# A change to a kernel

A Trainium2 kernel in Tile. Each change is traced through the code before it is run; then its result is given, and at the end why.

## The inputs

From the reference program:

~~~python
D_MODEL = 1024
BATCH = 1
SEQ = 256
DEPTH = 4
N_MIXERS = 3
D_FF = 2816
EPS = 1e-6
GDN_HEADS = 8
GDN_DK = 128
GDN_DV = 128
GDN_CONV = 4
GDN_CHUNK = 64
SC_WIDTH = 3
NSA_HEADS = 16
NSA_KV_HEADS = 4
NSA_GROUP = NSA_HEADS // NSA_KV_HEADS
NSA_DH = 64
CMP_BLOCK = 32
CMP_STRIDE = 16
CMP_HIDDEN = 256
SLC_BLOCK = 64
SLC_TOPK = 16
N_LOCAL = 2
WINDOW = 512
NSA_Q_BLOCK = 32
ROPE_THETA = 10000.0
NEG = -1e30
FORCE = 1e9
N_GDN = (DEPTH + 2) // 3
N_SC = (DEPTH + 1) // 3
N_NSA = DEPTH // 3
kernel_name = "hybrid_gdn_shortconv_nsa_macaron"
~~~

The reference program's inputs, by name, type and shape:

~~~text
x: float32 [1, 256, 1024]
positions: int32 [1, 256]
ffn_norm: float32 [4, 2, 1024]
ffn_w_gate_up: float32 [4, 2, 1024, 5632]
ffn_w_down: float32 [4, 2, 2816, 1024]
mixer_norm: float32 [4, 1024]
gdn_w_in: float32 [2, 1024, 4112]
gdn_conv_w: float32 [2, 4, 3072]
gdn_A_log: float32 [2, 8]
gdn_dt_bias: float32 [2, 8]
gdn_out_norm: float32 [2, 128]
gdn_w_out: float32 [2, 1024, 1024]
sc_w_in: float32 [1, 1024, 3072]
sc_conv_w: float32 [1, 3, 1024]
sc_w_out: float32 [1, 1024, 1024]
nsa_w_in: float32 [1, 1024, 2608]
nsa_q_norm: float32 [1, 64]
nsa_k_norm: float32 [1, 3, 64]
nsa_cmp_pe: float32 [1, 2, 32, 64]
nsa_cmp_w1: float32 [1, 2, 2048, 256]
nsa_cmp_b1: float32 [1, 2, 256]
nsa_cmp_w2: float32 [1, 2, 256, 64]
nsa_cmp_b2: float32 [1, 2, 64]
nsa_w_out: float32 [1, 1024, 1024]
~~~

## The kernel

This version passes the check below. Parts that the changes do not touch are left out, as marked.

~~~python
from contextlib import ExitStack
import concourse.bass as bass
import concourse.tile as tile
from concourse import mybir
from concourse._compat import with_exitstack
F32 = mybir.dt.float32
F32R = mybir.dt.float32r
BF16 = mybir.dt.bfloat16
I32 = mybir.dt.int32
AF = mybir.ActivationFunctionType
OP = mybir.AluOpType
AX = mybir.AxisListType
D = 1024
S = 256
DFF = 2816
KT = D // 128
FT = DFF // 128
EPS = 1e-6
ROPE_THETA = 10000.0
PI, TWO_PI = 3.1415925, 6.283185307179586
TWO_PI_PARTS = (6.28125, 0.0019350051879882812, 3.0199159819e-07)
ROUND = 12582912.0
GELU = 0.7978845608028654
class Weights:
    ROOM, LOADS = 6, 4
    def __init__(self, tc, ctx):
        self.nc = tc.nc
        self.raw_pool = ctx.enter_context(tc.tile_pool(name="raw", bufs=self.LOADS))
        self.part_pool = ctx.enter_context(tc.tile_pool(name="parts", bufs=self.ROOM))
        self.srcs, self.halves, self.last, self.kept = [], [], {}, set()
        self.raw, self.parts = {}, {}
        self.loaded = self.high = self.low = self.retired = self.freed = 0
    def add(self, srcs, halves):
        first, piece = len(self.srcs), len(self.halves) // 2
        self.srcs += srcs
        for n, view in halves:
            self.last[first + n] = len(self.halves)
            self.halves.append((first + n, view))
        return list(range(piece, len(self.halves) // 2))
    def keep(self, srcs):
        first = len(self.srcs)
        self.srcs += srcs
        self.kept.update(range(first, len(self.srcs)))
        return list(range(first, len(self.srcs)))
    def plain(self, c):
        return self.raw[c]
    def release(self, c):
        self.kept.remove(c)
        self.last[c] = -1
        self.free()
    def free(self):
        while self.freed < self.loaded and self.freed not in self.kept and self.last[self.freed] < self.low:
            self.freed += 1
        self.load()
    @staticmethod
    def view(t, dims):
        n = 1
        for d in dims:
            n *= d
        names = "abc"[:len(dims)]
        return t[:, :n].rearrange(f"p ({' '.join(names)}) -> p {' '.join(names)}", **dict(zip(names, dims)))
    def load(self):
        while self.loaded < min(self.freed + self.LOADS, len(self.srcs)):
            src = self.srcs[self.loaded]
            raw = self.view(self.raw_pool.tile([128, 2048], F32, name="raw"), src.shape[1:])
            if len(src.shape) == 4:
                for b in range(src.shape[2]):
                    self.nc.sync.dma_start(raw[:, :, b], src[:, :, b])
            else:
                self.nc.sync.dma_start(raw, src)
            self.raw[self.loaded] = raw
            self.loaded += 1
    def half(self, g):
        c, view = self.halves[g]
        return view(self.raw[c])
    def hi(self):
        g = self.high
        if g >= len(self.halves) or g >= self.retired + self.ROOM or self.halves[g][0] >= self.loaded:
            return
        raw = self.half(g)
        self.parts[g] = [self.view(self.part_pool.tile([128, 1024], F32R, name=x), raw.shape[1:])
                         for x in ("whi", "wlo")]
        self.nc.scalar.activation(self.parts[g][0], raw, AF.Copy)
        self.high += 1
    def lo(self, engine=None):
        g = self.low
        if g >= self.high:
            return
        (engine or self.nc.vector).tensor_sub(self.parts[g][1], self.half(g), self.parts[g][0])
        self.low += 1
        self.free()
    def ahead(self, i):
        while self.high < min(2 * i + 2, len(self.halves), self.retired + self.ROOM):
            before = self.high
            self.hi()
            self.lo()
            if self.high == before:
                break
        while self.low < self.high:
            self.lo()
    def use(self, i):
        assert 2 * i + 2 <= min(len(self.halves), self.retired + self.ROOM)
        self.ahead(i)
        assert self.low >= 2 * i + 2
    def retire(self, i):
        self.retired = 2 * i + 2
    def part(self, i, k):
        n = self.parts[2 * i][0].shape[1]
        return [x[:, k % n] for x in self.parts[2 * i + k // n]]
@with_exitstack
def kernel_body(ctx, tc, plan, a, out):
    nc = tc.nc
    ctx.enter_context(tc.manual_schedule())
    const = ctx.enter_context(tc.tile_pool(name="const", bufs=1))
    big = ctx.enter_context(tc.tile_pool(name="big", bufs=1))
    work = ctx.enter_context(tc.tile_pool(name="work", bufs=2))
    psum = ctx.enter_context(tc.tile_pool(name="psum", bufs=1, space=bass.MemoryType.PSUM))
    W = Weights(tc, ctx)
    def bank(tag="acc"):
        return psum.tile([128, 512], F32, name=tag, tag=tag, bufs=4)
    def mid():
        return bank("mid")
    def b8(dt, name, shape=(KT, S)):
        return big.tile([128, *shape], dt, name=name, tag="b8", bufs=10)
    def t2(name, shape=(2, S), dt=F32):
        return work.tile([128, *shape], dt, name=name, tag="t2", bufs=8)
    def add_pairs(w):
        w = w.rearrange("(k p) (t n) -> p k t n", p=128, t=2)
        ids = []
        for c in range(0, w.shape[3], 256):
            ids += W.add([w[:, h:h + 4, :, c:c + 256] for h in (0, 4)],
                         [(h, lambda r, s=s: r[:, :, :, s * 128:(s + 1) * 128]) for s in range(2) for h in range(2)])
        return ids
    def add_rows(w, rows):
        w = w.rearrange("(k p) n -> p k n", p=128)
        ids = []
        for c in range(0, rows // 128, 2):
            ids += W.add([w[:, c:c + 2]], [(0, lambda r, s=s: r[:, s:s + 1]) for s in range(2)])
        return ids
    def add_cols(w, c0, n):
        w = w.rearrange("(k p) n -> p k n", p=128)
        ids = []
        for c in range(c0, c0 + n, 512):
            ids += W.add([w[:, h:h + 4, c:c + 512] for h in (0, 4)],
                         [(h, lambda r, s=s: r[:, :, s * 256:(s + 1) * 256]) for s in range(2) for h in range(2)])
        return ids
    def add_wide(w, c):
        w = w.rearrange("(k p) n -> p k n", p=128)
        return W.add([w[:, h:h + 4, c:c + 512] for h in (0, 4)],
                     [(h, lambda r, s=s: r[:, 2 * s:2 * s + 2]) for h in range(2) for s in range(2)])
    steps = []
    for kind, layer, i in plan:
        if kind == "ffn":
            steps.append((add_pairs(a["ffn_w_gate_up"][layer, i]), add_rows(a["ffn_w_down"][layer, i], DFF)))
        if kind == "gdn":
            w = a["gdn_w_in"][i]
            steps.append((add_pairs(w[:, :2 * D]), add_pairs(w[:, 2 * D:4 * D]), add_rows(a["gdn_w_out"][i], D)))
        if kind == "nsa":
            w = a["nsa_w_in"][i]
            w1 = a["nsa_cmp_w1"][i].rearrange("s (h m p) n -> s h p m n", h=2, p=128)
            steps.append((add_wide(w, 1536), add_cols(w, 1024, 512), add_wide(w, 2048), W.keep([w1[0, 0], w1[0, 1]]),
                          add_wide(w, 0), W.keep([w1[1, 0], w1[1, 1]]), add_wide(w, 512),
                          add_rows(a["nsa_w_out"][i], D)))
        if kind == "sc":
            w = a["sc_w_in"][i]
            steps.append((add_pairs(w[:, D:]), add_cols(w, 0, D), add_rows(a["sc_w_out"][i], D)))
    W.load()
    ij = const.tile([128, 128], I32, name="ij")
    nc.gpsimd.iota(ij, pattern=[[1, 128]], base=0, channel_multiplier=-1)
    ident = const.tile([128, 128], F32, name="ident")
    nc.vector.tensor_scalar(ident, ij, 0.0, None, op0=OP.is_equal)
    ones = const.tile([128, 128], F32, name="ones")
    nc.vector.memset(ones, 1.0)
    neghalf = const.tile([128, 16], F32, name="neghalf")
    nc.vector.memset(neghalf, -0.5)
    x = const.tile([128, KT, S], F32, name="x")
    xin = b8(F32, "xin", (2, D))
# ... lines 178 to 181 left out
    p = bank()
    nc.tensor.transpose(p[:, :96], norm_rows, ident[:96, :96])
    norms = const.tile([128, 96], F32, name="norms")
    nc.vector.tensor_copy(norms, p[:, :96])
    for k in range(0, KT, 2):
        p = bank().rearrange("p (k t) -> p k t", k=2)
        for kk in range(2):
            for t in range(2):
                nc.tensor.transpose(p[:, kk, t * 128:(t + 1) * 128],
                                    xin[:, t, (k + kk) * 128:(k + kk + 1) * 128], ident)
        nc.vector.tensor_copy(x[:, k:k + 2], p)
    class Normed:
        pass
    def norm_start():
        n = Normed()
        n.hi, n.lo = b8(F32R, "xhi"), b8(F32R, "xlo")
        n.sq = b8(F32, "sq")
        return n
    def norm_hi(n, k, col):
        for kk in (k, k + 1):
            nc.scalar.activation(n.hi[:, kk], x[:, kk], AF.Copy, scale=norms[:, col + kk:col + kk + 1])
        nc.scalar.activation(n.sq[:, k:k + 2], x[:, k:k + 2], AF.Square)
    def norm_lo(n, k, col):
        for kk in (k, k + 1):
            nc.vector.scalar_tensor_tensor(n.lo[:, kk], x[:, kk], norms[:, col + kk:col + kk + 1], n.hi[:, kk],
                                           op0=OP.mult, op1=OP.subtract)
    def norm_squares(n):
        for m in (4, 2, 1):
            nc.vector.tensor_add(n.sq[:, :m], n.sq[:, :m], n.sq[:, m:2 * m])
    def norm_sums(n):
        p = bank()
        for t in range(2):
            nc.tensor.matmul(p[:, t:t + 1], n.sq[:, 0, t * 128:(t + 1) * 128], ones[:, :1], start=True, stop=True)
        n.r = work.tile([128, 2], F32, name="rcol")
        nc.vector.tensor_scalar(n.r, p[:, :2], 1.0 / D, EPS, op0=OP.mult, op1=OP.add)
        nc.gpsimd.tensor_tensor(n.r, n.r, neghalf[:, :2], op=OP.pow)
    def norm_rows(n):
        dg = t2("dg", (2, 128))
        for t in range(2):
            nc.vector.tensor_scalar(dg[:, t], ident, n.r[:, t:t + 1], None, op0=OP.mult)
        p = bank()[:, :S]
        nc.tensor.matmul(p, ones, dg, start=True, stop=True)
        W.lo()
        n.rb = work.tile([128, S], F32, name="rb")
        nc.vector.tensor_copy(n.rb, p)
    def mm3(o, w, x, first, last):
        nc.tensor.matmul(o, w[0], x[0], start=first, stop=False, skip_group_check=True)
        nc.tensor.matmul(o, w[0], x[1], start=False, stop=False, skip_group_check=True)
        nc.tensor.matmul(o, w[1], x[0], start=False, stop=last, skip_group_check=True)
    def pair(tag="acc"):
        return bank(tag).rearrange("p (s t) -> p s t", s=2)
    def rest(steps):
        while True:
            try:
                next(steps)
            except StopIteration as end:
                return end.value
    def add_rows_steps(pieces, inputs, ktiles, scale, next_col):
        outs = [pair("mid") for _ in range(4)]
        nn = None
# ... lines 242 to 268 left out
    def add_rows_out(*args):
        return rest(add_rows_steps(*args))
    def two_cols(j, acc, ks, n):
        for k in ks:
            hi, lo = W.part(j, k)
            if len(hi.shape) == 2:
                hi, lo = (v.rearrange("p (s c) -> p s c", s=2) for v in (hi, lo))
            for s in range(2):
                mm3(acc[:, s], (hi[:, s], lo[:, s]), (n.hi[:, k], n.lo[:, k]), k == 0 and s == 0, k == KT - 1)
    def dense(j, n, between=None):
        acc = pair()
        W.use(j)
        two_cols(j, acc, range(4), n)
        if between:
            between()
        two_cols(j, acc, range(4, KT), n)
        W.retire(j)
        return acc
    def two_first(pieces, n):
        accs = [dense(pieces[0], n), pair()]
        W.use(pieces[1])
# ... lines 290 to 300 left out
        return accs
    def ffn(pieces, n, next_col, loads):
        gu, dn = pieces
        hh, hl = [], []
# ... lines 305 to 323 left out
        accs = two_first(gu, n)
# ... lines 325 to 332 left out
    sc_taps = const.tile([128, 24], F32, name="sc_taps")
    def sc_consts():
        sc_rows = t2("sc_rows", (128,))[:24]
        nc.gpsimd.dma_start(sc_rows, a["sc_conv_w"].rearrange("l w (k p) -> (l w k) p", p=128))
        p = bank()
        nc.tensor.transpose(p[:, :24], sc_rows, ident[:24, :24])
        nc.vector.tensor_copy(sc_taps, p[:, :24])
    def sc(pieces, n, next_col):
        cx, bs, outs = pieces
# ... lines 342 to 359 left out
        accs = two_first(cx, n)
        rb2 = work.tile([128, S], F32, name="rb2", bufs=1)
# ... lines 362 to 379 left out
    G = Gdn()
    dram = ctx.enter_context(tc.tile_pool(name="dram", bufs=1, space=bass.MemoryType.DRAM))
    def small(name, shape, dt=F32):
        return work.tile([128, *shape], dt, name=name, bufs=1)
    def gdn_masks():
# ... lines 385 to 389 left out
        def shifted(src, n, f):
            nc.vector.tensor_scalar(i, src, n, None, op0=OP.logical_shift_right)
            nc.vector.tensor_copy(f, i)
            nc.vector.tensor_scalar(o, i, 1, None, op0=OP.bitwise_and)
        def before(n, name):
            p, c, d = (ff[:, q] for q in range(3))
            m = const.tile([128, 128], F32, name=name)
            shifted(ic, n, c)
            shifted(ip, n, p)
            nc.vector.tensor_copy(m, o)
            nc.vector.tensor_sub(d, p, c)
            nc.vector.scalar_tensor_tensor(m, d, 1.0, m, op0=OP.is_equal, op1=OP.mult)
            return m, p
        G.half = const.tile([128, 8], F32, name="half")
        nc.vector.memset(G.half, 0.5)
        G.m1, p = before(5, "gm1")
        i32 = t2("i32", (8, 32), I32)
        nc.gpsimd.iota(i32, pattern=[[-4, 8], [1, 32]], base=0, channel_multiplier=0)
        G.eye32 = const.tile([128, 8, 32], F32, name="eye32")
        nc.vector.tensor_copy(G.eye32, i32)
        nc.vector.tensor_scalar(G.eye32, G.eye32, p[:, :1], None, op0=OP.is_equal)
        G.m2, _ = before(6, "gm2")
        G.tri = const.tile([128, 128], F32, name="tri")
        nc.vector.tensor_scalar(G.tri, ij, 0.0, None, op0=OP.is_ge)
        if not hasattr(G, "identb"):
            G.identb = const.tile([128, 128], BF16, name="identb")
            nc.vector.tensor_copy(G.identb, ident)
        G.neg = const.tile([128, 2, 128], BF16, name="trineg")
# ... lines 418 to 428 left out
        on = small("onorm", (1,))
# ... lines 430 to 441 left out
        g.on = small("onhalf", (1,))
        nc.vector.tensor_scalar(g.on, on, 0.5, None, op0=OP.mult)
# ... lines 444 to 493 left out
    def converted(k, engine=None):
        if k in (1, 3):
            W.hi()
        if k == 4:
            W.lo(engine)
        if k == 6:
            W.lo()
    def tiles(j, n, engine=None):
        acc = pair()
        W.use(j)
        for k in range(KT):
            if k:
                yield
            two_cols(j, acc, [k], n)
            converted(k, engine)
        W.retire(j)
        return [acc]
    class Dense:
        def __init__(self, work):
            self.tails, self.done = [], 0
            self.steps, self.finished = self.run(work), False
        def run(self, work):
            for products, tail in work:
                acc = yield from products
                self.tails.append(tail(acc))
                yield
            self.finished = True
        def pump(self):
            self.tails = [t for t in self.tails if next(t, self) is not self]
        def fill(self, steps):
            for _ in range(steps):
                next(self.steps, None)
                self.done += 1
                self.pump()
        def until(self, step):
            self.fill(max(0, step - self.done))
        def meet(self, condition):
            while not condition():
                self.fill(1)
            print("met", self.done)
        def products(self):
            for _ in self.steps:
                self.done += 1
                self.pump()
    def l2(name, shape=(2, S), dt=F32):
        return work.tile([128, *shape], dt, name=name, tag="l2", bufs=5)
    def wait(steps):
        for _ in range(steps):
            yield
    def conv_silu(t, taps, tiles, o):
        for s, m in enumerate(tiles):
            nc.scalar.activation(o[:, s], t[:, s], AF.Copy, scale=taps[:, 72 + m:73 + m])
        yield from wait(2)
        for s, m in enumerate(tiles):
            for j in (1, 2, 3):
                c = (3 - j) * 24 + m
                nc.vector.scalar_tensor_tensor(o[:, s, j:], t[:, s, :S - j], taps[:, c:c + 1], o[:, s, j:],
                                               op0=OP.mult, op1=OP.add)
        yield from wait(4)
        nc.scalar.activation(t, o, AF.Tanh, scale=0.5)
        yield from wait(2)
        nc.vector.scalar_tensor_tensor(o, t, 1.0, o, op0=OP.add, op1=OP.mult)
    def four(tag="mid"):
        return bank(tag).rearrange("p (x c) -> p x c", x=4)
    def gdn(pieces, n, next_col, g):
        qk, vg, outs = pieces
        ss = small("ss", (2, 4, 2, 2))
        cq = small("gcq", (2, 4, 2))
        QK, H = {}, []
# ... lines 563 to 569 left out
        def scaled(acc):
            while not hasattr(n, "rb"):
                yield
            t = t2("g_t")
            nc.vector.tensor_mul(t, acc, n.rb[:, None, :].to_broadcast([128, 2, S]))
            yield
            return t
        def head_in(h, acc):
            t = yield from scaled(acc)
            o = l2("g_qk")
            yield from conv_silu(t, g.taps, (h, 8 + h), o)
            yield from wait(3)
            QK[h] = o
        def head_mid(h):
# ... lines 584 to 613 left out
        def vg_in(m, acc):
# ... lines 615 to 619 left out
            yield from conv_silu(t[:, :1], g.taps, (16 + m,), o)
            yield from wait(3)
            p = bank()[:, :256].rearrange("p (t c) -> p t c", t=2)
            for t in range(2):
# ... lines 624 to 628 left out
        def lanes(q):
# ... lines 630 to 646 left out
            db = dram.tile([4, 8, 32, 32], F32, name="db", bufs=2)
            di = dram.tile([4, 8, 32, 32], F32, name="di", bufs=2)
# ... lines 649 to 656 left out
            X = t2("g_inv", (2, 8, 32))
            V, T = X[:, 0], X[:, 1].rearrange("p e c -> p (e c)")
            nc.gpsimd.tensor_copy(V, G.eye32)
            yield from wait(3)
            M = h.ivt
            flat = db.rearrange("b h e c -> (b h) (e c)")
            nc.sync.dma_start(M.rearrange("p x c -> p (x c)"),
                              bass.AP(tensor=flat.tensor, offset=flat.offset, ap=[[0, 4], [1024, 32], [1, 1024]]))
            yield from wait(6)
            M = M.rearrange("p x (y c) -> p (x y) c", c=32)
            for k in range(31):
# ... lines 668 to 674 left out
            for r in range(4):
                nc.sync.dma_start(di.rearrange("b h (i r) c -> (b h) r i c", r=4)[:, r], V[32 * r:32 * r + 32])
            yield from wait(4)
            for b in range(4):
                r = slice(32 * b, 32 * b + 32)
                nc.sync.dma_start(h.iv[r, :, r], di[b].rearrange("h e c -> e h c"))
            yield from wait(16 if q == 0 else 10)
            h.ready = True
        def merges(q, tag):
            h = H[q]
            iv, ivt = ([v[:, 4 * x:4 * x + 4] for x in range(2)] for v in (h.iv, h.ivt))
            B = [h.B[:, 4 * x:4 * x + 4] for x in range(2)]
# ... lines 687 to 712 left out
        def scan(q, tag):
            h = H[q]
            D = h.D.rearrange("p (e t) -> p e t", t=2)
            v = h.v.rearrange("p (e t) c -> p e t c", t=2)
            iv, wT = h.iv, h.ivt[:, :4]
            def every(f):
                p = four(tag)
                for e in range(4):
                    f(e, p[:, e])
                return p
# ... lines 723 to 731 left out
            def new(e, o):
                nc.tensor.matmul(o, iv[:, 2 * e + 1], v[:, e, 1], start=True, stop=False)
                nc.tensor.matmul(o, wT[:, e], h.S[:, e], start=False, stop=True)
# ... lines 735 to 737 left out
            def out(e, o):
                nc.tensor.matmul(o, h.qd[:, e], h.S[:, e], start=True, stop=False)
                nc.tensor.matmul(o, h.ga[:, e, 1, 0], v[:, e, 1], start=False, stop=True)
# ... lines 741 to 770 left out
        dense = Dense([(tiles(qk[h], n, nc.gpsimd if h > 1 else None), lambda acc, h=h: head_in(h, acc[0])) for h in range(8)]
                      + [(tiles(vg[m], n), lambda acc, m=m: vg_in(m, acc[0])) for m in range(8)])
# ... lines 773 to 779 left out
        for _, steps in zip(decays, (2, 11, 2)):
            dense.fill(steps)
        for h in range(8):
# ... lines 783 to 785 left out
            if h % 4 == 3:
                dense.tails.append(lanes(h // 4))
                dense.pump()
        def during(chain, steps):
            for _ in chain:
                dense.fill(steps)
# ... lines 792 to 794 left out
        def outputs(q, tag):
            s, f = scan(q, tag), [finish(q, t, tag) for t in range(2)]
            for stage in ((s,), (s,), (s, f[0]), (s, f[0]), (f[1], f[0]), (f[1],), (f[1],)):
                for x in stage:
                    next(x)
                yield
# ... lines 801 to 803 left out
        early = iter(range(15))
        def filled(steps):
            for _ in range(steps):
                if next(early, None) is not None:
                    next(rows)
# ... lines 809 to 811 left out
        for chain, steps in ((merges(1, "acc"), 1), (outputs(1, "acc"), 1)):
# ... lines 813 to 815 left out
    def rows_of(dst, src):
        nc.gpsimd.dma_start(dst, bass.AP(tensor=src.tensor, offset=src.offset, ap=[[0, 128], [1, dst.shape[1]]]))
    def nsa_loads(g, i):
# ... lines 819 to 835 left out
        g.wg = [l2(x, (KT, 48), F32R) for x in ("wgh", "wgl")]
        nc.scalar.activation(g.wg[0], w, AF.Copy)
        nc.vector.tensor_sub(g.wg[1], w, g.wg[0])
        p = mid()
        nc.tensor.transpose(p[:, :32], rows[:32, 0], ident[:32, :32])
        nc.tensor.transpose(p[:, 32:36], rows[:4, 1], ident[:4, :4])
        g.pe = small("npe", (36,))
        nc.vector.tensor_copy(g.pe, p[:, :36])
        if not hasattr(G, "identb"):
            G.identb = const.tile([128, 128], BF16, name="identb")
            nc.vector.tensor_copy(G.identb, ident)
        g.neg = const.tile([128, 128], BF16, name="nneg")
        nc.vector.tensor_scalar(g.neg, ij, 0.0, -1e30, op0=OP.is_gt, op1=OP.mult)
# ... lines 849 to 857 left out
        T = l2("nang", (8, 32 * 2))
        inv = T[:, 0, :32]
        for f in range(32):
            nc.gpsimd.memset(inv[:, f:f + 1], 1.0 / ROPE_THETA ** (2 * f / 64))
        ang, n, v, sn, cs = (T[:, q].rearrange("p (t f) -> p t f", t=2) for q in range(1, 6))
        for t in range(2):
            nc.vector.tensor_scalar(ang[:, t], inv, pos[:, t:t + 1], None, op0=OP.mult)
# ... lines 865 to 871 left out
        nc.vector.tensor_scalar(cs, cs, -1.0, PI / 2, op0=OP.mult, op1=OP.add)
        nc.scalar.activation(sn, v, AF.Sin)
        nc.scalar.activation(cs, cs, AF.Sin)
        yield
        c = b8(F32, "nsa_c", (1792,))
        g.rope = c[:, :768].rearrange("p (q x t d) -> p q x t d", q=3, x=2, t=2)
        g.vc = c[:, 768:1792].rearrange("p (g x d) -> p g x d", g=4, x=4)
        for q, w in ((0, 0), (1, 2), (2, 3)):
            for h in range(2):
                own, other = (g.rows[:, w, None, 32 * x:32 * x + 32].to_broadcast([128, 2, 32]) for x in (h, 1 - h))
                f = slice(32 * h, 32 * h + 32)
                nc.vector.tensor_mul(g.rope[:, q, 0, :, f], cs, own)
                nc.vector.scalar_tensor_tensor(g.rope[:, q, 1, :, f], sn, 2.0 * h - 1.0, other,
                                               op0=OP.mult, op1=OP.mult)
        nc.vector.tensor_mul(g.rows[:, 1], g.rows[:, 1], g.rows[:, 0])
        nc.gpsimd.memset(g.vc, 0.0)
    def wide(js, n, engine=None):
        accs = [bank(), bank()]
        for q, j in enumerate(js):
            W.use(j)
            for kk in range(4):
                k = 4 * q + kk
                wh, wl = W.part(j, kk)
                for t in range(2):
                    if k or t:
                        yield
                    xh, xl = (v[:, k, t * 128:(t + 1) * 128] for v in (n.hi, n.lo))
                    nc.tensor.matmul(accs[t], xh, wh, start=k == 0, stop=False)
                    nc.tensor.matmul(accs[t], xh, wl, start=False, stop=False)
                    nc.tensor.matmul(accs[t], xl, wh, start=False, stop=k == KT - 1)
                    converted(2 * kk + t, engine)
            W.retire(j)
        return accs
    def nsa(pieces, n, next_col, g):
        sel, cc, win, w1k, q0, w1v, q1, outs = pieces
        ready = set()
        gates = small("ngates", (2, 16, 3))
        r2 = small("nr2", (2,))
        def gate_products():
            p = bank()[:48, :S]
            for k in range(KT):
                if k:
                    yield
                mm3(p, [v[:, k] for v in g.wg], (n.hi[:, k], n.lo[:, k]), k == 0, k == KT - 1)
            return p
        def gates_in(acc):
            c = t2("gate_rows", (S,))[:48]
            nc.scalar.activation(c, acc, AF.Copy)
            rh = small("nrh", (2,))
            nc.vector.tensor_scalar(rh, n.r, 0.5, None, op0=OP.mult)
            nc.vector.scalar_tensor_tensor(r2, n.r, 1.0 / 64, n.r, op0=OP.mult, op1=OP.mult)
            yield from wait(2)
            p = mid()[:, :96].rearrange("p (t c) -> p t c", t=2)
            for t in range(2):
                nc.tensor.transpose(p[:, t], c[:, t * 128:(t + 1) * 128], ident[:48, :48])
            yield
            for t in range(2):
                nc.scalar.activation(gates[:, t], p[:, t].rearrange("p (h x) -> p h x", x=3), AF.Tanh,
                                     scale=rh[:, t:t + 1])
            yield
            nc.vector.tensor_scalar(gates, gates, 0.5, 0.5, op0=OP.mult, op1=OP.add)
        kv2 = b8(F32, "kv2", (2, 4, S))
        blk = [l2("blk", (8, 4, 15)) for _ in range(2)]
        def cc_in(s, acc):
            while not hasattr(n, "rb"):
                yield
            ev = t2("ev")
            nc.vector.tensor_mul(ev, acc, n.rb[:, None, :].to_broadcast([128, 2, S]))
            yield from wait(2)
            nc.gpsimd.dma_start(kv2[:64, s, 1::2], ev[64:])
            nc.gpsimd.dma_start(kv2[64:, s, 0::2, :S - 1], ev[:64, :, 1:])
            nc.scalar.activation(kv2[:64, s, 0::2], ev[:64], AF.Copy)
            nc.scalar.activation(kv2[64:, s, 1::2, :S - 1], ev[64:, :, 1:], AF.Copy)
            yield from wait(8 if s == 0 else 10)
            while s and "blk" not in ready:
                yield
            for h in range(2):
                src = kv2[:, s, :, 16 * h:16 * h + 240].rearrange("p g (c m l) -> p g c m l", c=15, l=2)[..., 0]
                pe = g.pe[:, None, 16 * s + 8 * h:16 * s + 8 * h + 8].to_broadcast([128, 15, 8])
                for q in range(4):
                    nc.vector.tensor_add(blk[h][:, :, q].rearrange("p m c -> p c m"), src[:, q], pe)
                yield
            ready.add(("blk", s))
        def compress(s, ws):
            ph = mid()[:, :128].rearrange("p (x c) -> p x c", x=2)
            for h in range(2):
                w1 = W.plain(ws[h])
                for x in range(2):
                    if h + x:
                        yield
                    for m in range(8):
                        nc.tensor.matmul(ph[:, x, :60], w1[:, m, x * 128:(x + 1) * 128],
                                         blk[h][:, m].rearrange("p g c -> p (g c)"), start=h + x + m == 0,
                                         stop=h == 1 and m == 7, skip_group_check=True)
                W.release(ws[h])
            ready.add("blk")
            return ph
        hk = small("nhk", (2, 60))
        kc2 = small("nkc2", (4, 2, 16))
        def compressed(s, ph):
            z = t2("cz", (4, 2, 60))
            v, u, w = z[:, 0], z[:, 1], z[:, 2]
            for x in range(2):
                nc.vector.tensor_scalar(v[:, x], ph[:, x, :60], g.pe[:, 32 + 2 * s + x:33 + 2 * s + x], None, op0=OP.add)
            nc.vector.tensor_mul(u, v, v)
            nc.vector.tensor_scalar(u, u, 0.044715, 1.0, op0=OP.mult, op1=OP.add)
            nc.vector.tensor_mul(u, u, v)
            yield
            nc.scalar.activation(w, u, AF.Tanh, scale=GELU)
            yield from wait(2)
            if s == 0:
                nc.vector.scalar_tensor_tensor(hk, w, 1.0, v, op0=OP.add, op1=OP.mult)
                yield from wait(2)
                p = mid()
                for x in range(2):
                    nc.tensor.matmul(p[:60, :64], hk[:, x], g.w2[:, 0, x], start=x == 0, stop=x == 1)
                yield
                kc = t2("kc", (2, 64))[:60]
                nc.vector.scalar_tensor_tensor(kc[:, 0], p[:60, :64], 0.5, g.rows[:60, 4], op0=OP.mult, op1=OP.add)
                yield
                ms = small("ncms", (1,))[:60]
                nc.scalar.activation(kc[:, 1], kc[:, 0], AF.Square, accum_out=ms)
                yield
                nc.vector.tensor_scalar(ms, ms, 1.0 / 64, EPS, op0=OP.mult, op1=OP.add)
                nc.gpsimd.tensor_tensor(ms, ms, neghalf[:60, :1], op=OP.pow)
                yield from wait(2)
                nc.vector.scalar_tensor_tensor(kc[:, 1], kc[:, 0], ms, g.rows[:60, 1], op0=OP.mult, op1=OP.mult)
                nc.vector.tensor_copy(kc[:, 0], kc[:, 1])
                nc.vector.memset(kc2, 0.0)
                yield from wait(2)
                p = mid()
                nc.tensor.transpose(p[:, :60], kc, ident[:60, :60])
                yield
                for x in range(2):
                    r = slice(64 * x, 64 * x + 64)
                    nc.vector.tensor_copy(kc2[r, :, x, :15], p[r, :60].rearrange("p (g c) -> p g c", c=15))
            else:
                nc.vector.scalar_tensor_tensor(w, w, 1.0, v, op0=OP.add, op1=OP.mult)
                hv = []
                for x in range(2):
                    hv.append(t2("hv", (4, 4, 32)))
                    nc.gpsimd.memset(hv[x], 0.0)
                    h = w[:, x].rearrange("p (g c) -> p g c", c=15)[:, :, None]
                    nc.vector.tensor_copy(hv[x][..., :15], h.to_broadcast([128, 4, 4, 15]))
                yield from wait(2)
                p = mid()[:, :256].rearrange("p (g d) -> p g d", g=4)
                for h in range(4):
                    for x in range(2):
                        nc.tensor.matmul(p[:, h], hv[x][:, h].rearrange("p a c -> p (a c)"), g.w2[:, 1, x],
                                         start=x == 0, stop=x == 1)
                yield
                for x in range(4):
                    r = slice(32 * x, 32 * x + 32)
                    nc.vector.scalar_tensor_tensor(g.vc[r, :, x], p[r], 0.5,
                                                   g.rows[r, 5, None, :].to_broadcast([32, 4, 64]),
                                                   op0=OP.mult, op1=OP.add)
            ready.add(("compressed", s))
        kv = b8(F32, "kv", (2, 2, 512))
        kr = small("nkr", (2, 2, 4))
        kT = [b8(F32R, x, (2, 4, S)) for x in ("kTh", "kTl")]
        def root(r, t, scale):
            nc.vector.tensor_scalar(r, r, r2[:, t:t + 1], EPS, op0=OP.mult, op1=OP.add)
            flat = r if len(r.shape) == 2 else r.rearrange("p a b -> p (a b)")
            nc.gpsimd.tensor_tensor(flat, flat, neghalf[:, :flat.shape[1]], op=OP.pow)
            yield from wait(3)
            nc.vector.tensor_scalar(r, r, n.r[:, t:t + 1], scale, op0=OP.mult, op1=OP.mult)
        def rotate(src, cos, sin, shape):
            c, b = t2("rot_c", shape[1:]), t2("rot_s", shape[1:])
            nc.vector.tensor_mul(c, src, cos.to_broadcast(shape))
            half = [*shape[:-1], 32]
            for h in range(2):
                f, o = slice(32 * h, 32 * h + 32), slice(32 - 32 * h, 64 - 32 * h)
                nc.vector.tensor_mul(b[..., f], src[..., o], sin[..., f].to_broadcast(half))
            return c, b
        def twice(x):
            return x[:, :, None, :].to_broadcast([128, 4, 2, 64])
        def branch_in(br, accs):
            for t in range(2):
                nc.scalar.activation(kv[:, t, br, :256], accs[t][:, :256], AF.Copy)
                nc.scalar.activation(kv[:, t, br, 256:], accs[t][:, 256:], AF.Copy, scale=n.r[:, t:t + 1])
                sq = t2("ksq", (4, 64))
                nc.scalar.activation(sq, accs[t][:, :256].rearrange("p (g d) -> p g d", d=64), AF.Square)
                yield from wait(2)
                nc.vector.tensor_reduce(kr[:, t, br], sq, axis=AX.X, op=OP.add)
                yield
            while br == 0:
                if ("kr", 1) in ready:
                    return
                yield
            for t in range(2):
                yield from root(kr[:, t], t, 1.0)
                x = kv[:, t, :, :256].rearrange("p b (g d) -> p b g d", d=64)
                y, b = rotate(x, g.rope[:, 1:, 0, t, None, :], g.rope[:, 1:, 1, t, None, :], [128, 2, 4, 64])
                nc.vector.tensor_add(y, y, b)
                for b in range(2):
                    d = t2("kdup", (4, 2, 64))
                    nc.vector.tensor_mul(d, twice(y[:, b]),
                                         kr[:, t, b, :, None, None].to_broadcast([128, 4, 2, 64]))
                    yield from wait(2)
                    p = four()
                    for h in range(4):
                        nc.tensor.transpose(p[:, h], d[:, h], ident)
                    yield
                    c = slice(t * 128, (t + 1) * 128)
                    nc.scalar.activation(kT[0][:, b, :, c], p, AF.Copy)
                    yield
                    nc.vector.tensor_sub(kT[1][:, b, :, c], p, kT[0][:, b, :, c])
            ready.add(("kr", 1))
        Q = {}
        def queries_in(b, accs):
            f = Q[b] = Gdn()
            f.qr = b8(F32R, "qr", (8, S))
            qs = b8(F32, "qs", (2048,))
            f.qs = qs[:, :1024].rearrange("p (g t) -> p g t", t=S)
            f.pc = qs[:, 1024:1536].rearrange("p (t g c) -> p t g c", t=2, g=2)
            for t in range(2):
                c = slice(t * 128, (t + 1) * 128)
                x = accs[t].rearrange("p (h d) -> p h d", d=64)
                sq = t2("qsq", (8, 64))
                nc.scalar.activation(sq, x, AF.Square)
                yield
                r = work.tile([128, 8], F32, name="nqr")
                nc.vector.tensor_reduce(r, sq, axis=AX.X, op=OP.add)
                yield from root(r, t, 0.125)
                q = t2("qs", (8, 64))
                nc.vector.tensor_mul(q, x, r[:, :, None].to_broadcast([128, 8, 64]))
                y, sn = rotate(q, g.rope[:, 0, 0, t, None, :], g.rope[:, 0, 1, t, None, :], [128, 8, 64])
                yield from wait(2)
                p = four()
                for h in range(4):
                    nc.tensor.transpose(p[:, h], q[:, 2 * h:2 * h + 2], ident)
                yield
                nc.scalar.activation(f.qs[:, :, c], p, AF.Copy)
                for m in (0, 4):
                    d = t2("qdup", (4, 2, 64))
                    nc.vector.tensor_add(d, twice(y[:, m:m + 4]), twice(sn[:, m:m + 4]))
                    yield from wait(2)
                    p = four()
                    for h in range(4):
                        nc.tensor.transpose(p[:, h], d[:, h], ident)
                    yield
                    nc.scalar.activation(f.qr[:, m:m + 4, c], p, AF.Copy)
                    yield
                    nc.vector.tensor_sub(f.qr[64:, m:m + 4, c], p[64:], f.qr[64:, m:m + 4, c])
            ready.add(("queries", b))
            while ("compressed", 1) not in ready or ("compressed", 0) not in ready:
                yield
            for t in range(2):
                yield from compressed_weights(b, t)
            ready.add(("pc", b))
        def compressed_weights(b, t):
            f = Q[b]
            p = mid()[:, :128].rearrange("p (h c) -> p h c", c=16)
            for i in range(4):
                nc.tensor.matmul(p[:, 2 * i:2 * i + 2], f.qs[:, i, t * 128:(t + 1) * 128], kc2[:, 2 * b + i // 2],
                                 start=True, stop=True)
            s = t2("cs", (8, 16))
            yield
            nc.vector.tensor_add(s, p, g.cneg[:, t, None, :].to_broadcast([128, 8, 16]))
            m = work.tile([128, 8], F32, name="ncm")
            nc.vector.tensor_reduce(m, s, axis=AX.X, op=OP.max)
            nc.vector.tensor_sub(s, s, m[:, :, None].to_broadcast([128, 8, 16]))
            pc = t2("pc", (8, 32))
            nc.gpsimd.memset(pc, 0.0)
            yield
            nc.scalar.activation(s, s, AF.Exp)
            yield
            nc.vector.tensor_reduce(m, s, axis=AX.X, op=OP.add)
            nc.vector.reciprocal(m, m)
            nc.vector.scalar_tensor_tensor(m, gates[:, t, 8 * b:8 * b + 8, 0], g.any[:, t:t + 1], m,
                                           op0=OP.mult, op1=OP.mult)
            nc.vector.tensor_mul(pc[:, :, :16], s, m[:, :, None].to_broadcast([128, 8, 16]))
            yield from wait(2)
            p = mid()[:, :256].rearrange("p (g c) -> p g c", g=2)
            for h in range(2):
                nc.tensor.transpose(p[:, h], pc[:, 4 * h:4 * h + 4], ident)
            yield
            nc.scalar.activation(f.pc[:, t], p, AF.Copy)
        def cc_item(s):
            return tiles(cc[s], n), lambda acc: cc_in(s, acc[0])
        dense = Dense([(wide(sel, n, nc.gpsimd), lambda accs: branch_in(0, accs)), cc_item(0),
                       (gate_products(), gates_in), cc_item(1),
                       (wide(win, n, nc.gpsimd), lambda accs: branch_in(1, accs)),
                       (compress(0, w1k), lambda ph: compressed(0, ph)),
                       (wide(q0, n, nc.gpsimd), lambda accs: queries_in(0, accs)),
                       (compress(1, w1v), lambda ph: compressed(1, ph)),
                       (wide(q1, n, nc.gpsimd), lambda accs: queries_in(1, accs))])
        dense.fill(10)
        norm_sums(n)
        dense.fill(2)
        norm_rows(n)
        dense.meet(lambda: ("queries", 0) in ready and ("kr", 1) in ready)
        z = []
        items = [(h, t, x) for h in range(4) for t in range(2) for x in range(4)]
        P, PT, PO = {}, {}, {}
        tag = "mid"
        def scores(h, t, x):
            nk = 128 * (t + 1)
            p = pair(tag)
            q = Q[h // 2].qr[:, 4 * (h % 2) + x, t * 128:(t + 1) * 128]
            nc.tensor.matmul(p[:, :, :nk], q, kT[0][:, :, h, :nk], start=True, stop=False, skip_group_check=True)
            nc.tensor.matmul(p[:, :, :nk], q, kT[1][:, :, h, :nk], start=False, stop=False, skip_group_check=True)
            nc.tensor.matmul(p[:, :, nk - 128:nk], G.identb, g.neg[:, None, :].to_broadcast([128, 2, 128]),
                             start=False, stop=True, skip_group_check=True)
            nm, sm = work.tile([128, 2], F32, name="nnm", bufs=4), work.tile([128, 2], F32, name="nsm", bufs=4)
            nc.vector.tensor_reduce(nm, p[:, :, :nk], axis=AX.X, op=OP.max, negate=True)
            e = P[h, t, x] = t2("np")
            for b in range(2):
                nc.scalar.activation(e[:, b, :nk], p[:, b, :nk], AF.Exp, bias=nm[:, b:b + 1],
                                     accum_out=sm[:, b:b + 1])
            yield
            nc.vector.reciprocal(sm, sm)
            nc.vector.tensor_mul(sm, sm, gates[:, t, 4 * h + x, 1:])
            for b in range(2):
                nc.vector.tensor_scalar(e[:, b, :nk], e[:, b, :nk], sm[:, b:b + 1], None, op0=OP.mult)
        def turned(h, t, x):
            e = P.pop((h, t, x))
            pt = bank(tag).rearrange("p (b k c) -> p b k c", b=2, k=2)
            for b in range(2):
                for k in range(t + 1):
                    nc.tensor.transpose(pt[:, b, k], e[:, b, k * 128:(k + 1) * 128], ident)
            o = PT[h, t, x] = t2("npt", (2, 2, 128))
            if x % 2:
                nc.vector.tensor_copy(o[:, :, :t + 1], pt[:, :, :t + 1])
            else:
                nc.scalar.activation(o[:, :, :t + 1], pt[:, :, :t + 1], AF.Copy)
        def values(h, t, x):
            if (t, x) == (0, 0):
                PO[h] = pair()
            c = slice(t * 128, (t + 1) * 128)
            if x % 2 == 0:
                nc.tensor.matmul(PO[h][:, x // 2, c], g.vc[:, h, x:x + 2], Q[h // 2].pc[:, t, h % 2],
                                 start=t + x == 0, stop=False, skip_group_check=True)
            o = PO[h][64 * (x % 2):64 * (x % 2) + 64, x // 2, c]
            pt = PT.pop((h, t, x))
            for b in range(2):
                for k in range(t + 1):
                    nc.tensor.matmul(o, kv[:, k, b, 256 + 64 * h:320 + 64 * h], pt[:, b, k], start=False,
                                     stop=b == 1 and k == t, skip_group_check=True)
            if (t, x) == (1, 3):
                if not z:
                    z.extend((b8(F32R, "nzh"), b8(F32R, "nzl")))
                hs = slice(2 * h, 2 * h + 2)
                nc.scalar.activation(z[0][:, hs], PO[h], AF.Copy)
                nc.vector.tensor_sub(z[1][:, hs], PO[h], z[0][:, hs])
        rows = add_rows_steps(outs, lambda k: (z[0][:, k], z[1][:, k]), KT, 1.0, next_col)
        taken = 0
        running = []
        for q in range(len(items) + 3):
            if q == 16:
                dense.meet(lambda: ("queries", 1) in ready)
            if q == 19:
                dense.meet(lambda: not dense.tails)
                tag = "acc"
            if q == 3:
                dense.meet(lambda: ("pc", 0) in ready)
            if q < len(items):
                running.append(scores(*items[q]))
                next(running[-1])
            if 1 <= q <= len(items):
                next(running.pop(0), None)
            if 2 <= q < len(items) + 2:
                turned(*items[q - 2])
            if 3 <= q:
                values(*items[q - 3])
            if dense.tails or not dense.finished:
                dense.fill(2)
            elif tag == "acc" and taken < 8 * ((q - 4) // 8):
                next(rows)
                taken += 1
        return rest(rows)
    cols = []
    for kind, layer, i in plan:
        cols.append((layer * 2 + i) * 8 if kind == "ffn" else 64 + layer * 8)
    cols.append(None)
    n = norm_start()
    for k in range(0, KT, 2):
        norm_hi(n, k, cols[0])
        norm_lo(n, k, cols[0])
    norm_squares(n)
    W.ahead(2)
    def loads_of(kind, i):
        return gdn_loads(g, i) if kind == "gdn" else nsa_loads(g, i) if kind == "nsa" else iter(())
    g = Gdn()
    rest(loads_of(plan[0][0], plan[0][2]))
    for q, (kind, layer, i) in enumerate(plan):
        if kind == "ffn":
            then = (plan[q + 1:q + 2] or plan[:1])[0]
            n = ffn(steps[q], n, cols[q + 1], loads_of(then[0], then[2]))
        if kind == "gdn":
            n = gdn(steps[q], n, cols[q + 1], g)
        if kind == "nsa":
            n = nsa(steps[q], n, cols[q + 1], g)
        if kind == "sc":
            n = sc(steps[q], n, cols[q + 1])
    for t in range(2):
        for h in range(2):
            p = bank()
            for k in range(4):
                nc.tensor.transpose(p[:, k * 128:(k + 1) * 128], x[:, 4 * h + k, t * 128:(t + 1) * 128], ident)
            o = t2("o", (512,))
            nc.vector.tensor_copy(o, p)
            nc.sync.dma_start(out[0, t * 128:(t + 1) * 128, h * 512:(h + 1) * 512], o)
PLAN = [("ffn", 0, 0), ("gdn", 0, 0), ("ffn", 0, 1),
# ... lines 1276 to 1278 left out
_INS = ["x", "positions", "ffn_norm", "ffn_w_gate_up", "ffn_w_down", "mixer_norm",
# ... lines 1280 to 1283 left out
_OUTS = [((1, 256, 1024), "float32")]
def build(inputs, plan=PLAN):
    import numpy as _np
    import concourse.bacc as _bacc
    import concourse.tile as _tile
    from concourse import mybir as _mybir
    nc = _bacc.Bacc("TRN2", target_bir_lowering=False, num_devices=1)
    arrays, args = {}, {}
    for name in _INS:
        a = _np.ascontiguousarray(inputs[name])
        arrays[f"in_{name}_dram"] = a
        args[name] = nc.dram_tensor(f"in_{name}_dram", a.shape, _mybir.dt.from_np(a.dtype),
                                    kind="ExternalInput").ap()
    outs = [nc.dram_tensor(f"out_{i}_dram", shape, _mybir.dt.from_np(_np.dtype(dtype)),
                           kind="ExternalOutput").ap() for i, (shape, dtype) in enumerate(_OUTS)]
    with _tile.TileContext(nc) as tc:
        kernel_body(tc, plan, args, outs[0])
    return nc, arrays
def kernel(**inputs):
    from concourse.bass_utils import run_bass_kernel_spmd as _run
    nc, arrays = build(inputs)
    r = _run(nc, [arrays], core_ids=[0])
    return r.results[0]["out_0_dram"]
~~~

## The check

Each version is built for the chip and then run in the instruction-level simulator with its race detector on. The run must end, and the outputs must be finite and agree with the reference within bounds. A version can fail by a data race, a semaphore race, a deadlock, NaN or inf, wrong values, a read of memory that it has not written, or a refusal by the build. The simulator fills memory that was never written with NaN and refuses most reads of bytes that still belong to an earlier tile. Tile gives a tile its slot at its first write; tiles of one tag take their slots in the order in which the code first writes them, while other ready work may be reordered; a deadlock over slots is found when the kernel is built.

## Change 1, to the kernel above

~~~diff
--- before.py
+++ after.py
@@ -158,8 +158,8 @@
         if kind == "nsa":
             w = a["nsa_w_in"][i]
             w1 = a["nsa_cmp_w1"][i].rearrange("s (h m p) n -> s h p m n", h=2, p=128)
-            steps.append((add_wide(w, 1536), add_cols(w, 1024, 512), add_wide(w, 2048), W.keep([w1[0, 0], w1[0, 1]]),
-                          add_wide(w, 0), W.keep([w1[1, 0], w1[1, 1]]), add_wide(w, 512),
+            steps.append((add_wide(w, 1536), add_wide(w, 2048), add_wide(w, 0), add_cols(w, 1024, 512),
+                          W.keep([w1[0, 0], w1[0, 1]]), add_wide(w, 512), W.keep([w1[1, 0], w1[1, 1]]),
                           add_rows(a["nsa_w_out"][i], D)))
         if kind == "sc":
             w = a["sc_w_in"][i]
@@ -903,7 +903,7 @@
             W.retire(j)
         return accs
     def nsa(pieces, n, next_col, g):
-        sel, cc, win, w1k, q0, w1v, q1, outs = pieces
+        sel, win, q0, cc, w1k, q1, w1v, outs = pieces
         ready = set()
         gates = small("ngates", (2, 16, 3))
         r2 = small("nr2", (2,))
@@ -1102,17 +1102,21 @@
                     nc.tensor.transpose(p[:, h], q[:, 2 * h:2 * h + 2], ident)
                 yield
                 nc.scalar.activation(f.qs[:, :, c], p, AF.Copy)
-                for m in (0, 4):
-                    d = t2("qdup", (4, 2, 64))
-                    nc.vector.tensor_add(d, twice(y[:, m:m + 4]), twice(sn[:, m:m + 4]))
-                    yield from wait(2)
+                nc.vector.tensor_add(y, y, sn)
+                d = [t2("qd", (4, 2, 64)) for _ in range(2)]
+                for m in range(2):
+                    ym = y[:, 4 * m:4 * m + 4]
+                    hi = t2("qhi", (4, 64), F32R)
+                    nc.scalar.activation(hi, ym, AF.Copy)
+                    nc.gpsimd.tensor_copy(d[m][:, :, 0], hi)
+                    nc.vector.tensor_sub(d[m][:, :, 1], ym, hi)
+                yield from wait(3)
+                for m in range(2):
                     p = four()
                     for h in range(4):
-                        nc.tensor.transpose(p[:, h], d[:, h], ident)
+                        nc.tensor.transpose(p[:, h], d[m][:, h], ident)
                     yield
-                    nc.scalar.activation(f.qr[:, m:m + 4, c], p, AF.Copy)
-                    yield
-                    nc.vector.tensor_sub(f.qr[64:, m:m + 4, c], p[64:], f.qr[64:, m:m + 4, c])
+                    nc.scalar.activation(f.qr[:, 4 * m:4 * m + 4, c], p, AF.Copy)
             ready.add(("queries", b))
             while ("compressed", 1) not in ready or ("compressed", 0) not in ready:
                 yield
@@ -1149,13 +1153,13 @@
             nc.scalar.activation(f.pc[:, t], p, AF.Copy)
         def cc_item(s):
             return tiles(cc[s], n), lambda acc: cc_in(s, acc[0])
-        dense = Dense([(wide(sel, n, nc.gpsimd), lambda accs: branch_in(0, accs)), cc_item(0),
-                       (gate_products(), gates_in), cc_item(1),
+        dense = Dense([(wide(sel, n, nc.gpsimd), lambda accs: branch_in(0, accs)),
                        (wide(win, n, nc.gpsimd), lambda accs: branch_in(1, accs)),
+                       (wide(q0, n, nc.gpsimd), lambda accs: queries_in(0, accs)),
+                       (gate_products(), gates_in), cc_item(0), cc_item(1),
                        (compress(0, w1k), lambda ph: compressed(0, ph)),
-                       (wide(q0, n, nc.gpsimd), lambda accs: queries_in(0, accs)),
-                       (compress(1, w1v), lambda ph: compressed(1, ph)),
-                       (wide(q1, n, nc.gpsimd), lambda accs: queries_in(1, accs))])
+                       (wide(q1, n, nc.gpsimd), lambda accs: queries_in(1, accs)),
+                       (compress(1, w1v), lambda ph: compressed(1, ph))])
         dense.fill(10)
         norm_sums(n)
         dense.fill(2)
@@ -1164,6 +1168,8 @@
         z = []
         items = [(h, t, x) for h in range(4) for t in range(2) for x in range(4)]
         P, PT, PO = {}, {}, {}
+        zero = small("zero", (1,), BF16)
+        nc.vector.memset(zero, 0.0)
         tag = "mid"
         def scores(h, t, x):
             nk = 128 * (t + 1)
@@ -1198,17 +1204,20 @@
         def values(h, t, x):
             if (t, x) == (0, 0):
                 PO[h] = pair()
+                nc.tensor.matmul(PO[h], G.identb, zero[:, :1, None].to_broadcast([128, 2, S]), start=True, stop=False,
+                                 skip_group_check=True)
             c = slice(t * 128, (t + 1) * 128)
-            if x % 2 == 0:
-                nc.tensor.matmul(PO[h][:, x // 2, c], g.vc[:, h, x:x + 2], Q[h // 2].pc[:, t, h % 2],
-                                 start=t + x == 0, stop=False, skip_group_check=True)
             o = PO[h][64 * (x % 2):64 * (x % 2) + 64, x // 2, c]
             pt = PT.pop((h, t, x))
             for b in range(2):
                 for k in range(t + 1):
                     nc.tensor.matmul(o, kv[:, k, b, 256 + 64 * h:320 + 64 * h], pt[:, b, k], start=False,
-                                     stop=b == 1 and k == t, skip_group_check=True)
+                                     stop=False, skip_group_check=True)
             if (t, x) == (1, 3):
+                for q in range(2):
+                    for y in range(2):
+                        nc.tensor.matmul(PO[h][:, y, q * 128:(q + 1) * 128], g.vc[:, h, 2 * y:2 * y + 2],
+                                         Q[h // 2].pc[:, q, h % 2], start=False, stop=True, skip_group_check=True)
                 if not z:
                     z.extend((b8(F32R, "nzh"), b8(F32R, "nzl")))
                 hs = slice(2 * h, 2 * h + 2)
@@ -1223,7 +1232,7 @@
             if q == 19:
                 dense.meet(lambda: not dense.tails)
                 tag = "acc"
-            if q == 3:
+            if q == 10:
                 dense.meet(lambda: ("pc", 0) in ready)
             if q < len(items):
                 running.append(scores(*items[q]))
@@ -1235,7 +1244,7 @@
             if 3 <= q:
                 values(*items[q - 3])
             if dense.tails or not dense.finished:
-                dense.fill(2)
+                dense.fill(3)
             elif tag == "acc" and taken < 8 * ((q - 4) // 8):
                 next(rows)
                 taken += 1
~~~

### Trace

1. Hunks in the diff's order.
 - `steps`: the order of the weight sources in `W` becomes sel, win, q0, cc, w1k, q1, w1v, outs.
 - `nsa` unpacking: the names follow that order.
 - `queries_in`: the low half of `qr` is built before the transposes; new `t2` tiles `qd` and `qhi`, one `four()` bank per m.
 - `dense` list: the order becomes sel, win, q0, gates, cc 0, cc 1, compress 0, q1, compress 1. It touches the timing of every tail, the `acc` and `mid` banks, and the `l2` tiles `blk`.
 - `zero`: a [128,1] BF16 tile with a memset.
 - `values`: a zero matmul opens the `PO[h]` bank, and the compressed products move to the end of the head.
 - The `pc` meeting moves from q == 3 to q == 10, and the fill grows from 2 to 3.

2. Source order. The tuple is sel(1536), win(2048), q0(0), cc(1024), w1k, q1(512), w1v, outs, and the unpacking `sel, win, q0, cc, w1k, q1, w1v, outs` agrees. The `dense` list consumes the pieces in that order. When cc[1] is used, `ahead` has brought all cc halves to `low`, so the two cc sources are freed, and `load` reaches `freed + 4`: w1k's two blocks and q1's two. `W.plain(ws[h])` therefore finds its entry, and q1's sources fit beside the kept blocks. This closes.

3. `queries_in` values. `nc.vector.tensor_add(y, y, sn)` forms the rotated query. `hi` is its F32R rounding, `d[m][:, :, 0]` gets `hi`, and `d[m][:, :, 1]` gets `ym - hi`. After the transposes, rows 0..63 hold hi and rows 64..127 hold lo, the same layout as the old `f.qr[64:]` subtraction. The gpsimd copy goes from SBUF to SBUF, so PSUM is not touched by that engine. Every part of `d[m]` is written before the transposes. Closed.

4. `t2` slots (8). At the peak of the m loop, y, `d[0]`, `d[1]` and one `qhi` are live: four, since q's transposes and sn's add are already issued. At the end of a score iteration two `np` and one `npt` are live. That makes seven, before any tile of another tail. A compressed tail may add one or two, so the margin depends on the exact overlap. This stays an open risk, not a finding.

5. `values`. The zero matmul has `start=True` over the whole [128,2,256] pair, one 2 KiB bank, and all four quadrants. The Trainium skill's PSUM page states that a first matmul clears that bank's bits over the quadrants it writes and overwrites; later ones add where bits are set. So the `o` matmuls on 64-row halves and the final compressed ones all add. `zero` is memset before q = 0, and `G.identb` comes from `nsa_loads` or the masks. Item 7 reaches `values` at q = 10, after the meeting for `("pc", 0)`; item 23 reaches it at q = 26, after the q == 19 meeting that empties the tails. Closed.

6. `gates`. They are read on the second `next` of `scores`, at q = 1. After q0 finishes, gate_products takes 8 steps, then `gates_in` writes the last `tensor_scalar` on its fifth pump, about 12 steps after q0. `("queries", 0)` needs per t 1+3+2+1+3+2 = 12 yields, 24 in all, so the first meeting ends later. The gates are issued in time.

7. `acc` banks (4). sel's second bank is read at its fourth pump, long before q0 begins. q0's second bank is held until about pump 17, beside one gate bank and one cc bank, each read on the first pump of its tail. At most four at once. Closed.

8. `blk` under the new order. Question: are the `blk` tiles written before `compress(0, w1k)` reads them? `compress` contains no test of `("blk", 0)`; its first step issues `nc.tensor.matmul(ph[:, x, :60], w1[...], blk[h][:, m]...)` at once. Only the number of steps between cc 0 and compress 0 protects it.

9. Count with `fill`: each step runs `next(self.steps, None)` first and `self.pump()` after. Let T be the step at which `tiles(cc[0])` returns and its tail is appended. `tiles` yields at k = 1..7, so the item takes 8 nexts, and the append happens on the eighth. `cc_in(0)` then goes:
 - T: `ev` multiply, first yield of `wait(2)` (`n.rb` exists, since `norm_rows` came after 12 fills);
 - T+1: second yield;
 - T+2: the DMAs and activations into `kv2`, first yield of `wait(8)`;
 - T+3 .. T+9: the other seven yields;
 - T+10: the `tensor_add` into `blk[0]`;
 - T+11: the adds into `blk[1]`.

10. The products side: cc 1 takes T+1 .. T+8, its append included. At T+9 `compress(0)` starts and issues the eight matmuls of h = 0, x = 0, reading `blk[0]`. At T+10 it issues h = 0, x = 1, still before that step's pump, in which `blk[0]` is first written. At T+11 it reads `blk[1]`, which the pump of T+11 writes after it. So 24 matmuls are emitted before the writes of the tiles they read: 16 on `blk[0]`, 8 on `blk[1]`.

11. Could something separate the two? The meetings and fills between them only call `fill`, one step and one pump each, so the counts hold wherever the score loop stands. In the old list, gates (8), cc 1 (8) and the 16 steps of win lay between, 32 steps in place of 8, and `wait(8)` sufficed. Nor can ordering rescue it: dependencies follow the order in which code emits accesses, so the later adds become write-after-read on the matmuls. `blk = [l2("blk", ...) ...]` has no earlier write and no slot before the first one. The matmuls read a tile that nothing has written.

12. compress 1, for comparison: `cc_in(1)` waits 10 and then for `"blk"`, which compress 0 adds at T+12; q1's 16 steps lie between. That part closes.

13. Weighing. The read of `blk` ahead of its first write is certain from the step counts, on every schedule. The `t2` margin of step 4 is only a possibility. The forecast is an uninitialised read in the first compression; how the builder or simulator reports a tile read before any write could differ, with a refusal or stall at build as the lesser alternative.

Verdict before the run: it reads memory that it has not written, or goes out of bounds (chance of passing: 4 in 100).

### Result

The version deadlocked.

~~~text
DeadlockException: Deadlock detected!
Tile raw_16272 (needed by I-16273, InstDMACopy from kernel.py::68) is waiting for a slot of tag 'raw' (without tag= or offset=, a tile's tag is its name) of pool 'raw' (bufs=4); all of that tag's slots are held by raw_15507, raw_15525, raw_15527, raw_15530.
Tile qd_15703 (needed by I-15710, InstTensorCopy from kernel.py::1111) is waiting for a slot of tag 't2' of pool 'work' (bufs=8); all of that tag's slots are held by cs_15687, np_15554, np_15604, npt_15616, pc_15692, qd_15702, qhi_15708, rot_c_15676.
If the tiles on a line above must be live at the same time, raise bufs= for their tag or give some of them another tag.
  line 1313, in kernel: nc, arrays = build(inputs)
  line 1308, in build: with _tile.TileContext(nc) as tc:
~~~

## Trying a fix

On the `t2` line eight slots are held: `np_15554`, `np_15604`, `npt_15616` by the score loop; `cs_15687`, `pc_15692` by a `compressed_weights` tail; `rot_c_15676`, `qd_15702`, `qhi_15708` by `queries_in`. `qd_15703`, `d[1]`, is the ninth; the vector operations that would free slots follow it. The `raw` line is likely a consequence. Change 1 adds `qhi` and a second `qd` and lets the tails overlap by moving the `pc` meeting. `qhi` needs a slot elsewhere: an `l2` one serves, since `wg` and `blk` leave room.

Two reordering slips also need mending. `compress` outruns `blk`, as steps 8 to 10 found. `root` reads `r2` in `branch_in(1)` and `queries_in(0)` before `gates_in` writes it; it depends only on `n.r`.

~~~diff
--- before.py
+++ after.py
@@ -920,5 +920,4 @@
             rh = small("nrh", (2,))
             nc.vector.tensor_scalar(rh, n.r, 0.5, None, op0=OP.mult)
-            nc.vector.scalar_tensor_tensor(r2, n.r, 1.0 / 64, n.r, op0=OP.mult, op1=OP.mult)
             yield from wait(2)
             p = mid()[:, :96].rearrange("p (t c) -> p t c", t=2)
@@ -954,4 +953,6 @@
             ready.add(("blk", s))
         def compress(s, ws):
+            while ("blk", s) not in ready:
+                yield
             ph = mid()[:, :128].rearrange("p (x c) -> p x c", x=2)
             for h in range(2):
@@ -1107,5 +1108,5 @@
                 for m in range(2):
                     ym = y[:, 4 * m:4 * m + 4]
-                    hi = t2("qhi", (4, 64), F32R)
+                    hi = l2("qhi", (4, 64), F32R)
                     nc.scalar.activation(hi, ym, AF.Copy)
                     nc.gpsimd.tensor_copy(d[m][:, :, 0], hi)
@@ -1165,4 +1166,5 @@
         dense.fill(2)
         norm_rows(n)
+        nc.vector.scalar_tensor_tensor(r2, n.r, 1.0 / 64, n.r, op0=OP.mult, op1=OP.mult)
         dense.meet(lambda: ("queries", 0) in ready and ("kr", 1) in ready)
         z = []
~~~

At the failing point `t2` now carries `y`, two `qd`, `cs`, `pc` and three score tiles: eight exactly. `qhi` meets at most the two `wg` tiles, or no `blk` tile, in the five `l2` slots, unless left-out loads keep others. `compress` waits three extra steps, which shifts q1 and the second compression together, so their overlap stays. `r2` is written before any tail reads it. The zero margin in `t2` and the left-out `l2` users are the main risks. Chance of passing: 77 in 100.

The patched version passed the check.

The run confirms that the patched version passes; it was not run on a chip. The patch cures the fault: `qhi` takes an `l2` slot, and nine `t2` tiles become eight, with no margin. Nothing of the change is given up. The `compress` wait and the `r2` move were not tested alone. The try's "lets the tails overlap by moving the `pc` meeting" is false: the steps of `dense` set that overlap. Its "waits three extra steps" is false too: `("blk", 0)` is added in the pump of T+12, so `compress` starts its matmuls at T+13 in place of T+9, four steps later. Its caution about `l2` guessed at left-out loads.

## Why change 1 failed

The deciding rule is that a tile keeps its slot until its last access, read or write, is done; here all tails and the score loop share the eight slots of `t2`, as the code and the message show, and `tc.manual_schedule()` keeps each engine's instructions in the written order, so those behind the waiting write cannot free a slot. In the older kernel `queries_in` built one `qdup` at a time, so this block held three tiles: y, the sine part and `qdup`. Three more for the scores and two for the compressed weights still fitted.

On a chip. The build stops while the instructions are being ordered, so no program exists and nothing reaches a chip.

The trace in hindsight. Step 4 failed. It counted seven, allowed that another tail "may add one or two", and left "an open risk, not a finding". Pump counts would have closed it. With U the step at which q1's tail is appended, `compressed(1, ...)` starts at U+4 and is ready at U+10. `compressed_weights(0, 0)` starts at U+11, and `compressed_weights(0, 1)` first writes `cs` and `pc` at U+18. `queries_in(1)` reaches its second `qd` pair at U+19. Seven plus two is nine.

Steps 8 to 11 recount correctly, but their fault is not the one reported, so step 13's ranking was wrong. The patched version mends it with a wait in `compress`; no run showed it alone.

Step 6 tested only `gates`. `r2`, also written in `gates_in`, is read by `root` in tails that the change moved ahead of that write. No step visited it.

To carry over. When a change adds tiles to a shared tag and reorders generator tails, count the pumps to find which tails hold tiles at the same step, and sum all of them against `bufs` at the moment of each first write. For a moved tail, check every tile it writes, not only the best known one.
